# A change to a kernel

A Trainium2 kernel in Tile. Each change is traced through the code before it is run; then its result is given, and at the end why.

## The inputs

From the reference program:

~~~python
D_MODEL = 1024
BATCH = 1
SEQ = 512
DEPTH = 2
PLE_DIM = 256
N_MIXERS = 2
N_FOX_LAYERS = (DEPTH + 1) // 2
N_DIL_LAYERS = DEPTH // 2
FOX_HEADS = 16
FOX_HEAD_DIM = D_MODEL // FOX_HEADS
FOX_WIDTH = FOX_HEADS * FOX_HEAD_DIM
FOX_IN = 4 * FOX_WIDTH + FOX_HEADS
QUERY_BLOCK = 128
FORGET_BIAS_CENTER = 2.0
DIL_PATTERN = ((128, 1), (512, 4), (2048, 16))
DIL_GROUPS = len(DIL_PATTERN)
DIL_HEADS_PER_GROUP = 8
DIL_HEAD_DIM = D_MODEL // DIL_HEADS_PER_GROUP
DIL_HEADS = DIL_GROUPS * DIL_HEADS_PER_GROUP
DIL_QKV = DIL_HEADS * DIL_HEAD_DIM
DIL_WIDTH = DIL_HEADS_PER_GROUP * DIL_HEAD_DIM
DIL_IN = 3 * DIL_QKV + DIL_WIDTH
ALIBI_MAX_EXP = 8.0
RMS_EPS = 1e-6
kernel_name = "fox_dilated_hybrid_trunk"
_drawn_inputs = setup_inputs
def setup_inputs(seed: int = 0) -> dict:
    key = jax.random.key(seed)
    ks = jax.random.split(key, 14)
    f32 = jnp.float32
    nrm = lambda k, shape, fan_in: jax.random.normal(k, shape, f32) * fan_in ** -0.5
    return {
        "x": jax.random.normal(ks[0], (BATCH, SEQ, D_MODEL), f32),
        "p": jax.random.normal(ks[1], (DEPTH, BATCH, SEQ, PLE_DIM), f32),
        "fox_norm": 1.0 + 0.02 * jax.random.normal(ks[2], (N_FOX_LAYERS, D_MODEL), f32),
        "fox_w_in": nrm(ks[3], (N_FOX_LAYERS, D_MODEL, FOX_IN), D_MODEL),
        "fox_b_f": FORGET_BIAS_CENTER + 0.5 * jax.random.normal(ks[4], (N_FOX_LAYERS, FOX_HEADS), f32),
        "fox_w_out": nrm(ks[5], (N_FOX_LAYERS, FOX_WIDTH, D_MODEL), FOX_WIDTH),
        "dil_norm": 1.0 + 0.02 * jax.random.normal(ks[6], (N_DIL_LAYERS, D_MODEL), f32),
        "dil_w_in": nrm(ks[7], (N_DIL_LAYERS, D_MODEL, DIL_IN), D_MODEL),
        "dil_w_out": nrm(ks[8], (N_DIL_LAYERS, DIL_WIDTH, D_MODEL), DIL_WIDTH),
        "ple_w_up": nrm(ks[9], (DEPTH, PLE_DIM, D_MODEL), PLE_DIM),
        "ple_w_gate": nrm(ks[10], (DEPTH, D_MODEL, D_MODEL), D_MODEL),
        "final_norm": 1.0 + 0.02 * jax.random.normal(ks[11], (D_MODEL,), f32),
    }
def setup_inputs(seed=0):
    import zlib
    import numpy as np
    out = dict(_drawn_inputs(seed))
    spreads = {}
    factors = {'fox_norm': 7.237, 'dil_norm': 8.0, 'final_norm': 2.831}
    for name, (base, spread) in spreads.items():
        noise = np.random.default_rng([zlib.crc32(name.encode()), seed]).standard_normal(out[name].shape)
        drawn = base * np.exp(spread * noise) if base else spread * noise
        out[name] = __import__('jax').numpy.asarray(drawn.astype(out[name].dtype))
    for name, factor in factors.items():
        out[name] = (out[name] * factor).astype(out[name].dtype)
    return out
~~~

## The kernel

This version passes the check below. Parts that the changes do not touch are left out, as marked.

~~~python
from collections import deque
from contextlib import ExitStack
import concourse.bass as bass
import concourse.tile as tile
from concourse import mybir
from concourse._compat import with_exitstack
F32 = mybir.dt.float32
F32R = mybir.dt.float32r
I32 = mybir.dt.int32
AF = mybir.ActivationFunctionType
OP = mybir.AluOpType
PS = bass.MemoryType.PSUM
P, T, D, KT, NB = 128, 512, 1024, 8, 4
# ... lines 14 to 16 left out
def f32(ap):
    return ap.bitcast(F32)
@with_exitstack
def trunk_kernel(ctx, tc, x, p, fox_norm, fox_w_in, fox_b_f, fox_w_out, dil_norm, dil_w_in,
                 dil_w_out, ple_w_up, ple_w_gate, final_norm, out):
    nc = tc.nc
    PE, ACT, DVE, POOL, SP = nc.tensor, nc.scalar, nc.vector, nc.gpsimd, nc.sync
# ... lines 24 to 30 stand in the diff
        return f"{s}_{uid[0]}"
# ... lines 32 to 38 stand in the diff
        def add(self, w, k0, nk, c0, cw, pad=0):
            self.items.append((w, k0, nk, c0, cw, pad))
            return len(self.items) - 1
        def _load(self, i):
            w, k0, nk, c0, cw, pad = self.items[i]
            t = base.tile([P, nk, pad or cw], F32, tag="wraw", bufs=self.RAW, name=nm("wraw"))
            if pad:
                POOL.memset(t, 0.0)
            src = w[k0 * P:(k0 + nk) * P, c0:c0 + cw].rearrange("(k p) c -> p k c", p=P)
            SP.dma_start(t[:, :, :cw], src)
            self.raw[i] = t
        def _split(self, i):
            t = self.raw.pop(i)
            hi = base.tile(list(t.shape), F32R, tag="whi", bufs=self.SPLIT, name=nm("whi"))
            lo = base.tile(list(t.shape), F32R, tag="wlo", bufs=self.SPLIT, name=nm("wlo"))
            ACT.activation(hi, t, AF.Copy)
            DVE.tensor_tensor(lo, t, f32(hi), OP.subtract)
            self.parts[i] = (hi, lo)
        def prefetch(self, n):
            while self.nd < min(n, len(self.items)):
                self._load(self.nd)
                self.nd += 1
        def get(self, i):
            assert i == self.nu, (i, self.nu)
            self.nu += 1
            e = i + 1 + self.EARLY
            while self.ns < min(e, len(self.items)):
                self.prefetch(self.ns + 1)
                self._split(self.ns)
                self.ns += 1
            self.prefetch(i + 1 + self.AHEAD)
            return self.parts.pop(i)
    ws = Stream()
    fw, dw = fox_w_in[0], dil_w_in[0]
    def tok_granules(w, c0, nk=KT):
# ... lines 74 to 79 stand in the diff
    g_q, g_k, g_z = [], [], []
    for i in range(8):
        g_q.append(feat_granule(fw, i * P))
# ... lines 83 to 89 stand in the diff
    for hf in range(2):
        for g in range(3):
            g_dv[hf, g] = tok_granules(dw, 6144 + g * 1024 + hf * 512)
        for j in range(4 * hf, 4 * hf + 4):
            for g in range(3):
                g_dq[j, g] = feat_granule(dw, g * 1024 + j * P)
                g_dk[j, g] = feat_granule(dw, 3072 + g * 1024 + j * P)
            g_dz[j] = feat_granule(dw, 9216 + j * P)
    g_do = [tok_granules(dil_w_out[0], c * 512) for c in range(2)]
    g_g1 = [tok_granules(ple_w_gate[1], c * 512) for c in range(2)]
    class Side:
        def __init__(self):
            self.q, self.t, self.gens = deque(), 0, deque()
        def push(self, fn, lag=0):
            self.q.append((self.t + lag, fn))
        def tick(self, n=1.0):
            self.t += 1
            while self.q and self.q[0][0] <= self.t:
                self.q.popleft()[1]()
        def flush(self):
# ... lines 110 to 146 stand in the diff
        return a[:, k, :].rearrange("p (i r) -> p i r", r=4)[:, :, r]
    flip = [0]
    def feature_rows(act, granule, evac):
        wh, wl = ws.get(granule)
        t = bank(flip[0])
        flip[0] ^= 1
        for k in range(KT):
            xh, xl = act[0][:, k, :], act[1][:, k, :]
            PE.matmul(t, wh[:, k, :], xh, start=(k == 0), stop=False)
            PE.matmul(t, wh[:, k, :], xl, start=False, stop=False)
            PE.matmul(t, wl[:, k, :], xh, start=False, stop=(k == KT - 1))
            if k % 2 == 1:
                if k == KT - 1:
                    evac(t)
                yield
    def split_out(hi, lo, src):
# ... lines 163 to 170 stand in the diff
                           pattern=[[-1, P]], channel_multiplier=1)
    def act_pair(name):
        hi = base.tile([P, KT, T], F32R, tag="acthi", bufs=2, name=nm(name))
        lo = base.tile([P, KT, T], F32R, tag="actlo", bufs=2, name=nm(name))
        return hi, lo
    tb = [0]
    def transpose_to(act, k0, b, src):
        t = bank(4 + tb[0])
        tb[0] ^= 1
        for i in range(4):
            PE.transpose(t[:, i * P:(i + 1) * P], src[:, i * P:(i + 1) * P], ident)
        tv = t.rearrange("p (k n) -> p k n", k=4)
        split_out(act[0][:, k0:k0 + 4, b * P:(b + 1) * P],
                  act[1][:, k0:k0 + 4, b * P:(b + 1) * P], tv)
    def load_gain(g, pool, name):
        t = pool.tile([P, D], F32, tag="gain", bufs=1, name=nm(name))
        ACT.dma_start(t, bass.AP(tensor=g.tensor, offset=g.offset, ap=[[0, P], [1, D]]))
        return t
    def rstd_of(pool, ss):
# ... lines 190 to 195 stand in the diff
        for _ in range(3):
            DVE.scalar_tensor_tensor(t, y, xh, y, OP.mult, OP.mult)
            DVE.scalar_tensor_tensor(y, t, 1.5, y, OP.add, OP.mult)
# ... lines 199 to 218 stand in the diff
            for c in range(2):
                square_sum(sp, xs[b][:, c * 512:(c + 1) * 512], ss[:, c:c + 1])
            rstd = rstd_of(sp, ss)
# ... lines 222 to 242 stand in the diff
    POOL.affine_select(out=wide[:, 384:512], in_=wide[:, 384:512], compare_op=OP.is_ge, fill=BIG,
                       base=0, pattern=[[-1, P]], channel_multiplier=1)
    q1, q2, k1, k2 = ([fp.tile([P, T], F32R, name=f"{n}{s}") for s in "ab"]
                      for n in ("q1", "q2", "k1", "k2"))
    for s in range(2):
        o = 64 * (1 - s)
        DVE.memset(f32(q2[s])[o:o + 64], 0.0)
# ... lines 250 to 260 stand in the diff
    def f_evac(t):
        with tc.tile_pool(name="gate", bufs=1) as gp:
            u, e, w, l = (gp.tile([16, T], F32, name=nm("f")) for _ in range(4))
            ACT.activation(u, t[:16], AF.Identity, bias=bf)
            DVE.scalar_tensor_tensor(e, u, -1.0, u, OP.mult, OP.max)
            ACT.activation(e, e, AF.Exp, scale=-1.0)
            DVE.tensor_scalar(w, e, 1.0, None, OP.add)
            ACT.activation(l, w, AF.Ln)
            DVE.scalar_tensor_tensor(e, w, 1.0, e, OP.subtract, OP.subtract)
            ACT.activation(w, l, AF.Exp, scale=-1.0)
            DVE.tensor_tensor(e, e, w, OP.mult)
            DVE.tensor_tensor(l, l, e, OP.subtract)
            DVE.scalar_tensor_tensor(l, u, 0.0, l, OP.min, OP.subtract)
            DVE.tensor_tensor_scan(u, l, l, 0.0, OP.add, OP.bypass)
            ACT.activation(cc[:16], u, AF.Copy)
            DVE.tensor_tensor(cc[64:80], u, f32(cc[:16]), OP.subtract)
            ACT.preload_act_table_set("exp_and_others")
    drive(feature_rows(xnT, g_f, f_evac))
    drive(token_rows(xnT, range(4), g_v[1], blk, v_evac(1)))
    def q_evac(t):
        for s in range(2):
            a, o = 64 * s, 64 * (1 - s)
# ... lines 283 to 308 stand in the diff
            st["p"].append(pt)
            off = 0
            for b in range(NB):
                n = (b + 1) * P
                t = bank(2 + b % 2)
                nn = max(n, 256)
                PE.matmul(t[:, :nn], q1[s][:, b * P:(b + 1) * P], k1[s][:, :nn], start=True, stop=False)
                PE.matmul(t[:, :nn], q2[s][:, b * P:(b + 1) * P], k2[s][:, :nn], start=False, stop=True)
                DVE.tensor_tensor_reduce(out=pt[:, off:off + n], in0=t[:, :n], in1=wide[:, 512 - n:],
                                         scale=1.0, scalar=3e38, op0=OP.add, op1=OP.min,
# ... lines 319 to 333 stand in the diff
        for s in range(2):
            pt = st["p"][s]
            for grp in ((0,), (1,), (2, 3)):
                t = bank(4 + tb[0])
                tb[0] ^= 1
                n = 0
                for kb in grp:
                    for qb in range(kb, NB):
                        o = qb * (qb + 1) // 2 * P + kb * P
# ... lines 343 to 353 stand in the diff
                q0 = min(kb, 2) * P
# ... lines 355 to 470 stand in the diff
    POOL.affine_select(out=m0, in_=m0, compare_op=OP.is_ge, fill=BIG, base=P, pattern=[[-1, 256]],
                       channel_multiplier=1)
    POOL.affine_select(out=m0, in_=m0, compare_op=OP.is_ge, fill=BIG, base=0, pattern=[[1, 256]],
                       channel_multiplier=-1)
    POOL.iota(d1, pattern=[[-4, P]], base=0, channel_multiplier=4, allow_small_or_imprecise_dtypes=True)
    POOL.memset(m1, 0.0)
    POOL.affine_select(out=m1, in_=m1, compare_op=OP.is_ge, fill=BIG, base=0, pattern=[[-1, P]],
                       channel_multiplier=1)
    POOL.memset(m2, BIG)
    for n in range(32):
        POOL.affine_select(out=m2, in_=m2, compare_op=OP.not_equal, fill=0.0, base=-4 * n,
                           pattern=[[-1, P]], channel_multiplier=1)
    slope = lambda g, j: 2.0 ** (-8.0 * (g * 8 + j + 1) / 24)
    scale = 128 ** -0.5
    ozT2 = act_pair("ozT2")
    st_dram = {}
    def dil_scores(j, st):
        bias0 = dp.tile([P, 256], F32, tag="bias0", bufs=1, name=nm("bias0"))
        bias1 = dp.tile([P, 256], F32, tag="bias1", bufs=1, name=nm("bias1"))
        DVE.scalar_tensor_tensor(bias0, d0, slope(0, j), m0, OP.mult, OP.add)
        DVE.scalar_tensor_tensor(bias1[:, :P], d1, slope(1, j), m1, OP.mult, OP.add)
# ... lines 492 to 499 stand in the diff
            t = bank(2 + h)
            for b in (2 * h, 2 * h + 1):
                c0 = P if b == 0 else 0
                o = (b % 2) * 256
                PE.matmul(t[:, o + c0:o + 256], q[0][:, b * P:(b + 1) * P],
                          k[0][:, max(b - 1, 0) * P:(b + 1) * P], start=True, stop=True)
            for b in (2 * h, 2 * h + 1):
                c0 = P if b == 0 else 0
# ... lines 508 to 516 stand in the diff
            for r in (2 * h, 2 * h + 1):
                for g in (1, 2):
                    o = (r % 2) * 256 + (g - 1) * P
                    PE.matmul(t[:, o:o + P], q[g][:, r, :], k[g][:, r, :], start=True, stop=True)
            for r in (2 * h, 2 * h + 1):
# ... lines 522 to 551 stand in the diff
        for b in range(NB):
            c0 = P if b == 0 else 0
            DVE.tensor_scalar(p0[:, b, c0:], p0[:, b, c0:], w[:, 0, b:b + 1], None, OP.mult)
        for r in range(NB):
            DVE.tensor_scalar(p1[:, r, :], p1[:, r, :], w[:, 0, 4 + r:5 + r], None, OP.mult)
        yield
        yield
        pt0 = dp.tile([P, 8, P], F32, tag="pt0", bufs=1, name=nm("pt0"))
        pt1 = dp.tile([P, 8, P], F32, tag="pt1", bufs=1, name=nm("pt1"))
        for pp, pt, lo in ((p0, pt0, 1), (p1, pt1, 0)):
            for h in range(2):
                t = bank(4 + tb[0])
                tb[0] ^= 1
                first = lo if h == 0 else 0
                for n in range(first, 4):
                    m = 4 * h + n
                    PE.transpose(t[:, n * P:(n + 1) * P], pp[:, m // 2, (m % 2) * P:(m % 2 + 1) * P], ident)
                src = t[:, first * P:].rearrange("p (n q) -> p n q", q=P)
# ... lines 570 to 573 left out
                yield
        o0, o1 = bank(6), bank(7)
        for b in range(NB):
            cs = slice(b * P, (b + 1) * P)
            if b > 0:
                PE.matmul(o0[:, cs], v[0][:, b - 1, jc:jc + P], pt0[:, 2 * b, :], start=True, stop=False)
            PE.matmul(o0[:, cs], v[0][:, b, jc:jc + P], pt0[:, 2 * b + 1, :], start=(b == 0), stop=True)
        yield
        for r in range(NB):
            cs = slice(r * P, (r + 1) * P)
            for g in (1, 2):
                PE.matmul(o1[:, cs], v[g][:, r, jc:jc + P], pt1[:, 2 * r + g - 1, :],
                          start=(g == 1), stop=(g == 2))
        u = dp.tile([P, T], F32, tag="u", bufs=2, name=nm("u"))
        ACT.activation(u.rearrange("p (i r) -> p r i", r=4), o1.rearrange("p (r i) -> p r i", r=4), AF.Copy)
        DVE.tensor_tensor(u, o0, u, OP.add)
# ... lines 590 to 597 stand in the diff
        for g in range(3):
            def dv_evac(b, t, g=g, v=v):
                if b % 2:
# ... lines 601 to 610 stand in the diff
                for nme, gr, sc in (("q", g_dq, -scale), ("k", g_dk, 1.0)):
                    shape = [P, T] if g == 0 else [P, 4, P]
                    d = dp.tile(shape, F32, tag=f"{nme}{g}", bufs=1, name=nm(nme))
                    st[nme].append(d)
# ... lines 615 to 638 stand in the diff
def kernel(**inputs):
    import numpy as _np
    import concourse.bacc as _bacc
    import concourse.tile as _tile
    from concourse import mybir as _mybir
    from concourse.bass_utils import run_bass_kernel_spmd as _run
    nc = _bacc.Bacc("TRN2", target_bir_lowering=False, num_devices=1)
    arrays, args = {}, []
    for name in _INS:
        a = _np.ascontiguousarray(inputs[name])
        arrays[f"in_{name}_dram"] = a
        args.append(nc.dram_tensor(f"in_{name}_dram", a.shape, _mybir.dt.from_np(a.dtype), kind="ExternalInput").ap())
    for i, (shape, dtype) in enumerate(_OUTS):
        dt = _mybir.dt.from_np(_np.dtype(dtype))
        args.append(nc.dram_tensor(f"out_{i}_dram", shape, dt, kind="ExternalOutput").ap())
# ... lines 654 to 658 left out
~~~

## The check

Each version is built for the chip and then run in the instruction-level simulator with its race detector on. The run must end, and the outputs must be finite and agree with the reference within bounds. A version can fail by a data race, a semaphore race, a deadlock, NaN or inf, wrong values, a read of memory that it has not written, or a refusal by the build. The simulator fills memory that was never written with NaN and refuses most reads of bytes that still belong to an earlier tile. Tile gives a tile its slot at its first write; tiles of one tag take their slots in the order in which the code first writes them, while other ready work may be reordered; a deadlock over slots is found when the kernel is built.

## Change 1, to the kernel above

~~~diff
--- before.py
+++ after.py
@@ -24,7 +24,6 @@
     base = ctx.enter_context(tc.tile_pool(name="base", bufs=1))
     ps = ctx.enter_context(tc.tile_pool(name="ps", bufs=1, space=PS))
     dram = ctx.enter_context(tc.tile_pool(name="dram", bufs=1, space=bass.MemoryType.DRAM))
-    ctx.enter_context(tc.manual_schedule())
     uid = [0]
     def nm(s):
         uid[0] += 1
@@ -32,7 +31,7 @@
     def bank(i):
         return ps.tile([P, 512], F32, tag=f"bank{i}", bufs=1, name=nm("ps"))
     class Stream:
-        RAW, SPLIT, AHEAD, EARLY = 3, 3, 3, 1
+        RAW, SPLIT, AHEAD, EARLY = 3, 5, 3, 1
         def __init__(self):
             self.items, self.raw, self.parts = [], {}, {}
             self.nd = self.ns = self.nu = 0
@@ -74,6 +73,7 @@
         return [ws.add(w, k, 2, c0, 512) for k in range(0, nk, 2)]
     def feat_granule(w, c0):
         return ws.add(w, 0, KT, c0, P)
+    g_up0 = [ws.add(ple_w_up[0], 0, 2, c * 512, 512) for c in range(2)]
     g_v = [tok_granules(fw, 2048)]
     g_f = ws.add(fw, 0, KT, 4096, 16, pad=P)
     g_v.append(tok_granules(fw, 2560))
@@ -83,7 +83,6 @@
         g_k.append(feat_granule(fw, 1024 + i * P))
         g_z.append(feat_granule(fw, 3072 + i * P))
     g_fo = [tok_granules(fox_w_out[0], c * 512) for c in range(2)]
-    g_up0 = [ws.add(ple_w_up[0], 0, 2, c * 512, 512) for c in range(2)]
     g_g0 = [tok_granules(ple_w_gate[0], c * 512) for c in range(2)]
     g_up1 = [ws.add(ple_w_up[1], 0, 2, c * 512, 512) for c in range(2)]
     g_dv, g_dq, g_dk, g_dz = {}, {}, {}, {}
@@ -110,37 +109,51 @@
             while self.q:
                 self.q.popleft()[1]()
     side = Side()
-    def drive(main, gen=None, rate=1.0):
-        acc = 0.0
-        for _ in main:
+    chain = deque()
+    def step(n=1):
+        for _ in range(n):
+            while chain:
+                try:
+                    next(chain[0])
+                    break
+                except StopIteration:
+                    chain.popleft()
+    def drive(main, steps=1):
+        for i, _ in enumerate(main):
             side.tick()
-            if gen is not None:
-                acc += rate
-                while acc >= 1.0:
-                    acc -= 1.0
-                    next(gen, None)
-    def finish(gen):
-        for _ in gen:
-            pass
-    def token_rows(act, banks, granules, lhs, evac, group=1, nk=KT):
+            step(steps if isinstance(steps, int) else steps[i])
+    def finish():
+        while chain:
+            step()
+    def token_rows(act, banks, granules, lhs, evac, group=1, nk=KT, halves=False):
         tiles = [None] * NB
         ng = len(granules)
         for g0 in range(0, ng, group):
-            parts = [(gi, *ws.get(granules[gi])) for gi in range(g0, g0 + group)]
+            parts = {}
             for b in range(NB):
                 if tiles[b] is None:
                     tiles[b] = bank(banks[b])
-                for gi, wh, wl in parts:
-                    for kk in range(2):
-                        k = 2 * gi + kk
-                        xh, xl = lhs(act[0], k, b), lhs(act[1], k, b)
-                        first, last = k == 0, k == nk - 1
-                        PE.matmul(tiles[b], xh, wh[:, kk, :], start=first, stop=False)
-                        PE.matmul(tiles[b], xh, wl[:, kk, :], start=False, stop=False)
-                        PE.matmul(tiles[b], xl, wh[:, kk, :], start=False, stop=last)
-                if g0 + group == ng:
-                    evac(b, tiles[b])
-                yield
+                end = g0 + group >= ng
+                cols = ((0, 256), (256, 512)) if halves and b == NB - 1 and end else ((0, 512),)
+                for c0, c1 in cols:
+                    for gi in range(g0, min(g0 + group, ng)):
+                        if gi not in parts:
+                            parts[gi] = ws.get(granules[gi])
+                        wh, wl = parts[gi]
+                        o = tiles[b][:, c0:c1]
+                        for kk in range(2):
+                            k = 2 * gi + kk
+                            xh, xl = lhs(act[0], k, b), lhs(act[1], k, b)
+                            first, last = k == 0, k == nk - 1
+                            PE.matmul(o, xh, wh[:, kk, c0:c1], start=first, stop=False)
+                            PE.matmul(o, xh, wl[:, kk, c0:c1], start=False, stop=False)
+                            PE.matmul(o, xl, wh[:, kk, c0:c1], start=False, stop=last)
+                        if gi == ng - 1:
+                            if len(cols) > 1:
+                                evac(b, o, c0, c1)
+                            else:
+                                evac(b, o)
+                        yield
     def blk(a, k, b):
         return a[:, k, b * P:(b + 1) * P]
     def residue(a, k, r):
@@ -163,8 +176,6 @@
         ACT.activation(hi, src, AF.Copy)
         DVE.tensor_tensor(lo, src, f32(hi), OP.subtract)
     ident = base.tile([P, P], F32, name="ident")
-    dist = base.tile([P, 256], F32, name="dist")
-    tmp0 = base.tile([P, 256], F32, name="tmp0")
     def consts():
         POOL.memset(ident, 0.0)
         POOL.affine_select(out=ident, in_=ident, compare_op=OP.not_equal, fill=1.0, base=0,
@@ -190,6 +201,8 @@
         w = pool.tile([P, 4], F32, tag="rstd", bufs=4, name=nm("rstd"))
         ms, xh, y, t = (w[:, i:i + 1] for i in range(4))
         DVE.tensor_tensor(ms, ss[:, 0:1], ss[:, 1:2], OP.add)
+        for i in range(2, ss.shape[1]):
+            DVE.tensor_tensor(ms, ms, ss[:, i:i + 1], OP.add)
         DVE.tensor_scalar(ms, ms, 1.0 / D, EPS, OP.mult, OP.add)
         DVE.tensor_scalar(xh, ms, -0.5, None, OP.mult)
         DVE.tensor_scalar(y.bitcast(I32), ms.bitcast(I32), -0.5, 1597463007.0, OP.mult, OP.add)
@@ -199,20 +212,44 @@
         return y
     def square_sum(pool, src, acc):
         j = pool.tile([P, 512], F32, tag="junk", bufs=1, name=nm("junk"))
-        ACT.activation(j, src, AF.Square, accum_out=acc)
+        ACT.activation(j[:, :src.shape[1]], src, AF.Square, accum_out=acc)
     fox = ExitStack()
     vp = fox.enter_context(tc.tile_pool(name="foxv", bufs=1))
     xnT = act_pair("xnT")
+    up_dram = [[dram.tile([P, D], F32, name=f"up{l}_dram{b}") for b in range(NB)] for l in range(2)]
+    h_dram = [dram.tile([P, D], F32, name=f"h_dram{b}") for b in range(NB)]
+    def load_p(L, pool):
+        pin = pool.tile([P, NB, 256], F32, tag="pin", bufs=1, name=nm("pin"))
+        for b in range(NB):
+            SP.dma_start(pin[:, b, :], p[L, 0, b * P:(b + 1) * P, :])
+        return pin
+    def up_rows(L, pool, pin, granules):
+        pT = [pool.tile([P, 2, T], F32R, tag=f"pT{i}", bufs=1, name=nm("pT")) for i in range(2)]
+        for k in range(2):
+            t = bank(4 + tb[0])
+            tb[0] ^= 1
+            for b in range(NB):
+                PE.transpose(t[:, b * P:(b + 1) * P], pin[:, b, k * P:(k + 1) * P], ident)
+            split_out(pT[0][:, k, :], pT[1][:, k, :], t)
+        for c in range(2):
+            def evac(b, t):
+                u = pool.tile([P, 512], F32, tag="upo", bufs=3, name=nm("upo"))
+                ACT.activation(u, t, AF.Copy, scale=0.5)
+                SP.dma_start(up_dram[L][b][:, c * 512:(c + 1) * 512], u)
+            yield from token_rows(pT, range(4), [granules[c]], blk, evac, nk=2)
     with tc.tile_pool(name="start", bufs=1) as sp:
-        xs = []
-        for b in range(NB):
-            t = sp.tile([P, D], F32, tag="x", bufs=4, name=nm("x"))
-            ACT.dma_start(t, x[0, b * P:(b + 1) * P, :])
-            xs.append(t)
-            if b == 0:
-                gain = load_gain(fox_norm, sp, "gain")
-                ws.prefetch(2)
         consts()
+        pin = load_p(0, sp)
+        ws.prefetch(1)
+        xs = [sp.tile([P, D], F32, tag="x", bufs=4, name=nm("x")) for _ in range(NB)]
+        def load_x(b):
+            SP.dma_start(xs[b], x[0, b * P:(b + 1) * P, :])
+        load_x(0)
+        ws.prefetch(2)
+        load_x(1)
+        gain = load_gain(fox_norm, sp, "gain")
+        load_x(2)
+        load_x(3)
         ACT.preload_act_table_set("natural_log_exp_and_others")
         def start_block(b):
             ss = sp.tile([P, 2], F32, tag="ss", bufs=2, name=nm("ss"))
@@ -222,21 +259,22 @@
             xn = sp.tile([P, D], F32, tag="xn", bufs=2, name=nm("xn"))
             DVE.scalar_tensor_tensor(xn, xs[b], rstd, gain, OP.mult, OP.mult)
             for c in range(2):
-                transpose_to(xnT, 4 * c, b, xn[:, c * 512:(c + 1) * 512])
-        start_block(0)
+                side.push(lambda c=c: transpose_to(xnT, 4 * c, b, xn[:, c * 512:(c + 1) * 512]), 1)
         v_hi = vp.tile([P, NB, D], F32R, name="v_hi")
         v_lo = vp.tile([P, NB, D], F32R, name="v_lo")
         def v_evac(c):
             def f(b, t):
                 split_out(v_hi[:, b, c * 512:(c + 1) * 512], v_lo[:, b, c * 512:(c + 1) * 512], t)
             return f
-        n = 0
-        for _ in token_rows(xnT, range(4), g_v[0], blk, v_evac(0), group=2):
-            n += 1
-            if n < NB:
-                start_block(n)
-            else:
-                side.tick()
+        for n, _ in enumerate(up_rows(0, sp, pin, g_up0)):
+            side.tick()
+            if n in (4, 7):
+                start_block((n - 4) // 3)
+        side.flush()
+        for n, _ in enumerate(token_rows(xnT, range(4), g_v[0], blk, v_evac(0), group=4)):
+            side.tick()
+            if n in (1, 4):
+                start_block(2 + (n - 1) // 3)
     fp = fox.enter_context(tc.tile_pool(name="fox", bufs=1))
     wide = fp.tile([P, 512], F32, name="wide")
     DVE.memset(wide, 0.0)
@@ -250,11 +288,9 @@
         DVE.memset(f32(q2[s])[o:o + 2], 1.0)
         DVE.memset(f32(k2[s])[o:o + 64], 0.0)
     PTN = 1408
-    pth = [fp.tile([P, PTN], F32R, name=f"pth{s}") for s in range(2)]
-    ptl = [fp.tile([P, PTN], F32R, name=f"ptl{s}") for s in range(2)]
-    for s in range(2):
-        DVE.memset(f32(pth[s])[:, 1152:1280], 0.0)
-        DVE.memset(f32(ptl[s])[:, 1152:1280], 0.0)
+    pth, ptl = (fp.tile([P, PTN], F32R, name=n) for n in ("pth", "ptl"))
+    DVE.memset(f32(pth)[:, 1152:1280], 0.0)
+    DVE.memset(f32(ptl)[:, 1152:1280], 0.0)
     bf = fp.tile([16, 1], F32, name="bf")
     ACT.dma_start(bf, fox_b_f.rearrange("o h -> h o"))
     cc = fp.tile([P, T], F32R, name="cc")
@@ -283,26 +319,29 @@
             ACT.activation(q1[s][a:a + 64], t[a:a + 64], AF.Copy, scale=-0.125)
             DVE.scalar_tensor_tensor(q1[s][o:o + 64], t[a:a + 64], -0.125, f32(q1[s])[a:a + 64],
                                      OP.mult, OP.subtract)
-            DVE.tensor_copy(q2[s][a:a + 64], f32(q1[s])[a:a + 64])
-    def k_evac(i):
+            ACT.activation(q2[s][a:a + 64], t[a:a + 64], AF.Copy, scale=-0.125)
+    def c_rows(i):
+        for s in range(2):
+            o = 64 * (1 - s)
+            POOL.dma_start(k2[s][o:o + 2], cc.rearrange("(s p) n -> s p n", s=2)[:, 2 * i + s, :])
+    def k_evac(t):
+        for s in range(2):
+            a, o = 64 * s, 64 * (1 - s)
+            ACT.activation(k1[s][a:a + 64], t[a:a + 64], AF.Copy)
+            DVE.tensor_tensor(k2[s][a:a + 64], t[a:a + 64], f32(k1[s])[a:a + 64], OP.subtract)
+            ACT.activation(k1[s][o:o + 64], t[a:a + 64], AF.Copy)
+    def silu2_evac(dst):
         def f(t):
-            for s in range(2):
-                a, o = 64 * s, 64 * (1 - s)
-                POOL.dma_start(k2[s][o:o + 2],
-                               cc.rearrange("(s p) n -> s p n", s=2)[:, 2 * i + s, :])
-                ACT.activation(k1[s][a:a + 64], t[a:a + 64], AF.Copy)
-                DVE.tensor_tensor(k2[s][a:a + 64], t[a:a + 64], f32(k1[s])[a:a + 64], OP.subtract)
-                DVE.tensor_copy(k1[s][o:o + 64], f32(k1[s])[a:a + 64])
-        return f
-    def silu2_evac(pool, dst):
-        def f(t):
-            th = pool.tile([P, T], F32, tag="th", bufs=1, name=nm("th"))
-            ACT.activation(th, t, AF.Tanh, scale=0.5)
-            DVE.scalar_tensor_tensor(dst, th, 1.0, t, OP.add, OP.mult)
+            ACT.activation(dst, t, AF.Tanh, scale=0.5)
+            DVE.scalar_tensor_tensor(dst, dst, 1.0, t, OP.add, OP.mult)
         return f
     ozT = act_pair("ozT")
     def fox_scores(st):
-        st["p"], st["l"] = [], []
+        st["p"] = []
+        late = deque()
+        def normalize(w, b, pr):
+            DVE.reciprocal(w[:, 8 + b:9 + b], w[:, 4 + b:5 + b])
+            DVE.tensor_scalar(pr, pr, w[:, 8 + b:9 + b], None, OP.mult)
         for s in range(2):
             pt = fp.tile([P, 1280], F32, tag="prob", bufs=2, name=nm("prob"))
             w = fp.tile([P, 12], F32, tag="fstat", bufs=4, name=nm("fstat"))
@@ -319,15 +358,14 @@
                                          accum_out=w[:, b:b + 1])
                 ACT.activation(pt[:, off:off + n], pt[:, off:off + n], AF.Exp, scale=-1.0,
                                bias=w[:, b:b + 1], accum_out=w[:, 4 + b:5 + b])
+                while len(late) > 1:
+                    late.popleft()()
+                late.append(lambda w=w, b=b, pr=pt[:, off:off + n]: normalize(w, b, pr))
                 off += n
                 if b > 0:
                     yield
-            DVE.reciprocal(w[:, 8:12], w[:, 4:8])
-            off = 0
-            for b in range(NB):
-                n = (b + 1) * P
-                DVE.tensor_scalar(pt[:, off:off + n], pt[:, off:off + n], w[:, 8 + b:9 + b], None, OP.mult)
-                off += n
+        while late:
+            late.popleft()()
     PTO = (0, 512, 896, 1152)
     def fox_values(i, st, sz):
         oz = fp.tile([P, T], F32, tag="oz", bufs=1, name=nm("oz"))
@@ -343,11 +381,11 @@
                         PE.transpose(t[:, n:n + P], pt[:, o:o + P], ident)
                         n += P
                 if grp == (2, 3):
-                    split_out(pth[s][:, 896:1152], ptl[s][:, 896:1152], t[:, :256])
-                    split_out(pth[s][:, 1280:1408], ptl[s][:, 1280:1408], t[:, 256:384])
+                    split_out(pth[:, 896:1152], ptl[:, 896:1152], t[:, :256])
+                    split_out(pth[:, 1280:1408], ptl[:, 1280:1408], t[:, 256:384])
                 else:
                     o = PTO[grp[0]]
-                    split_out(pth[s][:, o:o + n], ptl[s][:, o:o + n], t[:, :n])
+                    split_out(pth[:, o:o + n], ptl[:, o:o + n], t[:, :n])
                 yield
             ot = bank(6 + s)
             for kb in range(NB):
@@ -355,116 +393,85 @@
                 n = T - q0
                 o = PTO[kb]
                 vh, vl = (v[:, kb, i * P:(i + 1) * P] for v in (v_hi, v_lo))
-                PE.matmul(ot[:, q0:], vh, pth[s][:, o:o + n], start=(kb == 0), stop=False)
-                PE.matmul(ot[:, q0:], vh, ptl[s][:, o:o + n], start=False, stop=False)
-                PE.matmul(ot[:, q0:], vl, pth[s][:, o:o + n], start=False, stop=(kb == NB - 1))
+                PE.matmul(ot[:, q0:], vh, pth[:, o:o + n], start=(kb == 0), stop=False)
+                PE.matmul(ot[:, q0:], vh, ptl[:, o:o + n], start=False, stop=False)
+                PE.matmul(ot[:, q0:], vl, pth[:, o:o + n], start=False, stop=(kb == NB - 1))
             a = 64 * s
             DVE.scalar_tensor_tensor(oz[a:a + 64], ot[a:a + 64], 0.5, sz[a:a + 64], OP.mult, OP.mult)
+            if s == 1:
+                split_out(ozT[0][:, i, :], ozT[1][:, i, :], oz)
             yield
-        split_out(ozT[0][:, i, :], ozT[1][:, i, :], oz)
-        yield
-    tail = None
+    c_rows(0)
     for i in range(8):
-        drive(feature_rows(xnT, g_q[i], q_evac), tail)
-        drive(feature_rows(xnT, g_k[i], k_evac(i)), tail, 1.25)
-        if tail is not None:
-            finish(tail)
+        drive(feature_rows(xnT, g_q[i], q_evac), (2, 1, 1, 1))
+        if i > 0:
+            c_rows(i)
+        drive(feature_rows(xnT, g_k[i], k_evac), 1)
         st = {}
-        sc = fox_scores(st)
         sz = fp.tile([P, T], F32, tag="sz", bufs=2, name=nm("sz"))
-        drive(feature_rows(xnT, g_z[i], silu2_evac(fp, sz)), sc, 1.5)
-        finish(sc)
-        tail = fox_values(i, st, sz)
-    def mid_layer(L, act, g_out, g_up, g_gate, resid, prev_tail, prev_stack, nxt, g_next=None,
-                  up_from=None):
-        st = {"open": True}
+        chain.extend((fox_scores(st), fox_values(i, st, sz)))
+        drive(feature_rows(xnT, g_z[i], silu2_evac(sz)), (1 if i else 0, 1, 2, 1))
+    def mid_layer(L, act, g_out, g_gate, resid, prev, g_next, done, halves=False):
         env = {}
         def open_mid():
-            prev_stack.close()
-            mp = env["pool"] = ctx_mid.enter_context(tc.tile_pool(name=f"mid{L}", bufs=1))
+            finish()
+            prev.close()
+            mp = env["pool"] = mid.enter_context(tc.tile_pool(name=f"mid{L}", bufs=1))
             env["h"] = mp.tile([P, NB, D], F32, name=nm("h"))
             env["up"] = mp.tile([P, NB, D], F32, name=nm("up"))
-            env["xr"] = []
             for b in range(NB):
-                t = mp.tile([P, D], F32, tag="xr", bufs=4, name=nm("xr"))
-                SP.dma_start(t, resid(b))
-                env["xr"].append(t)
+                SP.dma_start(env["h"][:, b, :], resid(b))
+            for b in range(NB):
+                SP.dma_start(env["up"][:, b, :], up_dram[L][b])
             env["hT"] = act_pair("hT")
-            if up_from is not None:
-                for b in range(NB):
-                    SP.dma_start(env["up"][:, b, :], up_from[b])
+            env["gain"] = load_gain(g_next, mp, "gain")
+            env["ss"] = mp.tile([P, NB, 3], F32, name=nm("ss"))
         def out_evac(c):
             def f(b, t):
-                if "pool" not in env:
-                    finish(prev_tail)
+                if not env:
                     open_mid()
-                s = slice(c * 512, (c + 1) * 512)
-                DVE.tensor_tensor(env["h"][:, b, s], t, env["xr"][b][:, s], OP.add)
-                side.push(lambda: transpose_to(env["hT"], 4 * c, b, env["h"][:, b, s]), 2)
+                h = env["h"][:, b, c * 512:(c + 1) * 512]
+                DVE.tensor_tensor(h, t, h, OP.add)
+                side.push(lambda: transpose_to(env["hT"], 4 * c, b, h), 2)
             return f
-        drive(token_rows(act, range(4), g_out[0], blk, out_evac(0)), prev_tail, 1.25)
+        drive(token_rows(act, range(4), g_out[0], blk, out_evac(0)), [1] * 11 + [100] + [1] * 4)
         drive(token_rows(act, range(4), g_out[1], blk, out_evac(1)))
-        mp, h, up, hT = env["pool"], env["h"], env["up"], env["hT"]
-        if g_up is not None:
-            drive(up_rows(L, mp, g_up, up, None))
-        gain = load_gain(g_next, mp, "gain")
-        ss = mp.tile([P, NB, 2], F32, name=nm("ss"))
+        mp, h, up, hT, ss = (env[n] for n in ("pool", "h", "up", "hT", "ss"))
         def gate_evac(c):
-            def f(b, t):
-                s = slice(c * 512, (c + 1) * 512)
-                th = mp.tile([P, 512], F32, tag="th", bufs=2, name=nm("th"))
+            def f(b, t, c0=0, c1=512):
+                s = slice(c * 512 + c0, c * 512 + c1)
+                th = mp.tile([P, 512], F32, tag="th", bufs=3, name=nm("th"))[:, :c1 - c0]
                 ACT.activation(th, t, AF.Tanh, scale=0.5)
                 DVE.scalar_tensor_tensor(th, th, 1.0, up[:, b, s], OP.add, OP.mult)
                 DVE.tensor_tensor(h[:, b, s], h[:, b, s], th, OP.add)
-                square_sum(mp, h[:, b, s], ss[:, b, c:c + 1])
-                if c == 1:
-                    nxt(b, mp, h, ss[:, b, :], gain)
+                n = c + (c0 > 0)
+                square_sum(mp, h[:, b, s], ss[:, b, n:n + 1])
+                if halves and b == NB - 1:
+                    DVE.tensor_tensor(h[:, b, s], h[:, b, s], env["gain"][:, s], OP.mult)
+                if s.stop == D:
+                    done(b, mp, h, ss[:, b, :n + 1], env["gain"])
             return f
         drive(token_rows(hT, range(4), g_gate[0], blk, gate_evac(0)))
-        drive(token_rows(hT, range(4), g_gate[1], blk, gate_evac(1)))
-    def up_rows(L, pool, granules, dst, spill):
-        pT = [pool.tile([P, 2, T], F32R, tag=f"pT{i}", bufs=1, name=nm("pT")) for i in range(2)]
-        pin = pool.tile([P, NB, 256], F32, tag="pin", bufs=1, name=nm("pin"))
-        SP.dma_start(pin, p[L, 0].rearrange("(b p) c -> p b c", p=P))
-        for k in range(2):
-            t = bank(4 + tb[0])
-            tb[0] ^= 1
-            for b in range(NB):
-                PE.transpose(t[:, b * P:(b + 1) * P], pin[:, b, k * P:(k + 1) * P], ident)
-            split_out(pT[0][:, k, :], pT[1][:, k, :], t)
+        drive(token_rows(hT, range(4), g_gate[1], blk, gate_evac(1), group=4, halves=halves))
+        return mp
+    xn2T = []
+    def to_dil(b, mp, h, ss, gain):
+        if b == 0:
+            xn2T.append(act_pair("xn2T"))
+        SP.dma_start(h_dram[b], h[:, b, :])
+        rstd = rstd_of(mp, ss)
+        xn = mp.tile([P, D], F32, tag="xn", bufs=2, name=nm("xn"))
+        DVE.scalar_tensor_tensor(xn, h[:, b, :], rstd, gain, OP.mult, OP.mult)
         for c in range(2):
-            def evac(b, t):
-                s = slice(c * 512, (c + 1) * 512)
-                ACT.activation(dst[:, b, s], t, AF.Copy, scale=0.5)
-                if spill is not None and c == 1:
-                    SP.dma_start(spill[b], dst[:, b, :])
-            yield from token_rows(pT, (0, 1, 2, 3), [granules[c]], blk, evac, nk=2)
-    h_dram = [dram.tile([P, D], F32, name=f"h_dram{b}") for b in range(NB)]
-    up_dram = [dram.tile([P, D], F32, name=f"up_dram{b}") for b in range(NB)]
-    ctx_mid = ExitStack()
-    xn2 = {}
-    def to_dil(b, mp, h, ss, gain):
-        def f():
-            if b == 0:
-                xn2["T"] = act_pair("xn2T")
-            rstd = rstd_of(mp, ss)
-            xn = mp.tile([P, D], F32, tag="xn", bufs=2, name=nm("xn"))
-            DVE.scalar_tensor_tensor(xn, h[:, b, :], rstd, gain, OP.mult, OP.mult)
-            SP.dma_start(h_dram[b], h[:, b, :])
-            xn2[b] = xn
-            for c in range(2):
-                side.push(lambda c=c: transpose_to(xn2["T"], 4 * c, b, xn[:, c * 512:(c + 1) * 512]), 2)
-        side.push(f, 1)
-        xn2["pool"], xn2["h"] = mp, h
-    mid_layer(0, ozT, g_fo, g_up0, g_g0, lambda b: x[0, b * P:(b + 1) * P, :], tail, fox,
-              to_dil, g_next=dil_norm)
-    up1 = xn2["pool"].tile([P, NB, D], F32, tag="up1", bufs=1, name="up1")
-    drive(up_rows(1, xn2["pool"], g_up1, up1, up_dram))
+            side.push(lambda c=c: transpose_to(xn2T[0], 4 * c, b, xn[:, c * 512:(c + 1) * 512]), 3)
+    mid = ExitStack()
+    mp = mid_layer(0, ozT, g_fo, g_g0, lambda b: x[0, b * P:(b + 1) * P, :], fox, dil_norm, to_dil)
+    drive(up_rows(1, mp, load_p(1, mp), g_up1))
     side.flush()
-    ctx_mid.close()
+    mid.close()
     dil = ExitStack()
     dp = dil.enter_context(tc.tile_pool(name="dil", bufs=1))
-    xT = xn2["T"]
+    xT = xn2T[0]
     d0, m0, d1, m1, m2 = (dp.tile([P, n], F32, name=f"dm{i}") for i, n in enumerate((256, 256, P, P, P)))
     POOL.iota(d0, pattern=[[-1, 256]], base=P, channel_multiplier=1, allow_small_or_imprecise_dtypes=True)
     POOL.memset(m0, 0.0)
@@ -492,8 +499,8 @@
         DVE.scalar_tensor_tensor(bias1[:, P:], d1, slope(2, j), m2, OP.mult, OP.add)
         p0 = dp.tile([P, NB, 256], F32, tag="p0", bufs=2, name=nm("p0"))
         p1 = dp.tile([P, NB, 256], F32, tag="p1", bufs=2, name=nm("p1"))
-        own = dp.tile([P, 2, 8], F32, tag="own", bufs=2, name=nm("own"))
-        oth = dp.tile([P, 2, 8], F32, tag="oth", bufs=2, name=nm("oth"))
+        own = dp.tile([P, 8, 2], F32, tag="own", bufs=2, name=nm("own"))
+        oth = dp.tile([P, 8, 2], F32, tag="oth", bufs=2, name=nm("oth"))
         st.update(p0=p0, p1=p1, own=own, oth=oth)
         q, k = st["q"], st["k"]
         for h in range(2):
@@ -508,9 +515,9 @@
                 o = (b % 2) * 256
                 DVE.tensor_tensor_reduce(out=p0[:, b, c0:], in0=t[:, o + c0:o + 256], in1=bias0[:, c0:],
                                          scale=1.0, scalar=3e38, op0=OP.add, op1=OP.min,
-                                         accum_out=own[:, 0, b:b + 1])
+                                         accum_out=own[:, b, 0:1])
                 ACT.activation(p0[:, b, c0:], p0[:, b, c0:], AF.Exp, scale=-1.0,
-                               bias=own[:, 0, b:b + 1], accum_out=own[:, 1, b:b + 1])
+                               bias=own[:, b, 0:1], accum_out=own[:, b, 1:2])
             yield
         for h in range(2):
             t = bank(2 + h)
@@ -522,30 +529,28 @@
                 o = (r % 2) * 256
                 DVE.tensor_tensor_reduce(out=p1[:, r, :], in0=t[:, o:o + 256], in1=bias1,
                                          scale=1.0, scalar=3e38, op0=OP.add, op1=OP.min,
-                                         accum_out=own[:, 0, 4 + r:5 + r])
+                                         accum_out=own[:, 4 + r, 0:1])
                 ACT.activation(p1[:, r, :], p1[:, r, :], AF.Exp, scale=-1.0,
-                               bias=own[:, 0, 4 + r:5 + r], accum_out=own[:, 1, 4 + r:5 + r])
+                               bias=own[:, 4 + r, 0:1], accum_out=own[:, 4 + r, 1:2])
             yield
-        da = dram.tile([2, T], F32, tag="sta", bufs=2, name=nm("sta"))
-        db = dram.tile([2, T], F32, tag="stb", bufs=2, name=nm("stb"))
-        for s in range(2):
-            POOL.dma_start(da[s].rearrange("(b p) -> p b", p=P), own[:, s, 0:4])
-            POOL.dma_start(db[s].rearrange("(i r) -> i r", r=4), own[:, s, 4:8])
-        for s in range(2):
-            POOL.dma_start(oth[:, s, 0:4], db[s].rearrange("(b p) -> p b", p=P))
-            POOL.dma_start(oth[:, s, 4:8], da[s].rearrange("(i r) -> i r", r=4))
+        da = dram.tile([T, 2], F32, tag="sta", bufs=2, name=nm("sta"))
+        db = dram.tile([T, 2], F32, tag="stb", bufs=2, name=nm("stb"))
+        SP.dma_start(da.rearrange("(b p) s -> p b s", p=P), own[:, 0:4, :])
+        SP.dma_start(db.rearrange("(i r) s -> i r s", r=4), own[:, 4:8, :])
+        POOL.dma_start(oth[:, 4:8, :], da.rearrange("(i r) s -> i r s", r=4))
+        POOL.dma_start(oth[:, 0:4, :], db.rearrange("(b p) s -> p b s", p=P))
     def dil_values(j, st, sz):
-        for _ in range(6):
+        for _ in range(4):
             yield
         own, oth, p0, p1, v = st["own"], st["oth"], st["p0"], st["p1"], st["v"]
         jc = (j % 4) * P
         w = dp.tile([P, 4, 8], F32, tag="alpha", bufs=2, name=nm("alpha"))
-        DVE.tensor_tensor(w[:, 2, :], own[:, 0, :], oth[:, 0, :], OP.min)
-        DVE.tensor_tensor(w[:, 0, :], w[:, 2, :], own[:, 0, :], OP.subtract)
-        DVE.tensor_tensor(w[:, 1, :], w[:, 2, :], oth[:, 0, :], OP.subtract)
+        DVE.tensor_tensor(w[:, 2, :], own[:, :, 0], oth[:, :, 0], OP.min)
+        DVE.tensor_tensor(w[:, 0, :], w[:, 2, :], own[:, :, 0], OP.subtract)
+        DVE.tensor_tensor(w[:, 1, :], w[:, 2, :], oth[:, :, 0], OP.subtract)
         ACT.activation(w[:, 0:2, :], w[:, 0:2, :], AF.Exp)
-        DVE.tensor_tensor(w[:, 2, :], w[:, 0, :], own[:, 1, :], OP.mult)
-        DVE.tensor_tensor(w[:, 3, :], w[:, 1, :], oth[:, 1, :], OP.mult)
+        DVE.tensor_tensor(w[:, 2, :], w[:, 0, :], own[:, :, 1], OP.mult)
+        DVE.tensor_tensor(w[:, 3, :], w[:, 1, :], oth[:, :, 1], OP.mult)
         DVE.tensor_tensor(w[:, 2, :], w[:, 2, :], w[:, 3, :], OP.add)
         DVE.reciprocal(w[:, 3, :], w[:, 2, :])
         DVE.tensor_tensor(w[:, 0, :], w[:, 0, :], w[:, 3, :], OP.mult)
@@ -590,8 +595,6 @@
         DVE.scalar_tensor_tensor(u, u, 0.5, sz, OP.mult, OP.mult)
         split_out(ozT2[0][:, j, :], ozT2[1][:, j, :], u)
         yield
-    tail = None
-    v = None
     for hf in range(2):
         v = [dp.tile([P, NB, 512], F32, tag=f"v{g}", bufs=(2 if g == 0 else 1), name=nm("v"))
              for g in range(3)]
@@ -601,10 +604,7 @@
                     ACT.activation(v[g][:, b, :], t, AF.Copy)
                 else:
                     DVE.tensor_copy(v[g][:, b, :], t)
-            drive(token_rows(xT, range(4), g_dv[hf, g], blk if g == 0 else residue, dv_evac), tail)
-            if tail is not None and g == 0:
-                finish(tail)
-                tail = None
+            drive(token_rows(xT, range(4), g_dv[hf, g], blk if g == 0 else residue, dv_evac))
         for j in range(4 * hf, 4 * hf + 4):
             st = {"q": [], "k": [], "v": v}
             for g in range(3):
@@ -615,24 +615,27 @@
                     def qk_evac(t, d=d, g=g, sc=sc):
                         src = t if g == 0 else t.rearrange("p (i r) -> p r i", r=4)
                         ACT.activation(d, src, AF.Copy, scale=sc)
-                    drive(feature_rows(xT, gr[j, g], qk_evac), tail)
-            if tail is not None:
-                finish(tail)
+                    drive(feature_rows(xT, gr[j, g], qk_evac))
+            finish()
             sz = dp.tile([P, T], F32, tag="sz", bufs=2, name=nm("sz"))
-            sc_gen = dil_scores(j, st)
-            drive(feature_rows(xT, g_dz[j], silu2_evac(dp, sz)), sc_gen)
-            finish(sc_gen)
-            tail = dil_values(j, st, sz)
+            chain.extend((dil_scores(j, st), dil_values(j, st, sz)))
+            drive(feature_rows(xT, g_dz[j], silu2_evac(sz)), (0, 1, 1, 1))
     def to_out(b, mp, h, ss, gain):
         rstd = rstd_of(mp, ss)
         o = mp.tile([P, D], F32, tag="o", bufs=2, name=nm("o"))
-        DVE.scalar_tensor_tensor(o, h[:, b, :], rstd, gain, OP.mult, OP.mult)
-        SP.dma_start(out[0, b * P:(b + 1) * P, :], o)
-    ctx_mid = ExitStack()
-    mid_layer(1, ozT2, g_do, None, g_g1, lambda b: h_dram[b], tail, dil, to_out,
-              g_next=final_norm, up_from=up_dram)
+        dst = out[0, b * P:(b + 1) * P, :]
+        if b == NB - 1:
+            DVE.tensor_scalar(o[:, :512], h[:, b, :512], rstd, None, OP.mult)
+            ACT.activation(o[:, 512:], h[:, b, 512:], AF.Copy, scale=rstd)
+            SP.dma_start(dst[:, :512], o[:, :512])
+            ACT.dma_start(dst[:, 512:], o[:, 512:])
+        else:
+            DVE.scalar_tensor_tensor(o, h[:, b, :], rstd, gain, OP.mult, OP.mult)
+            SP.dma_start(dst, o)
+    mid = ExitStack()
+    mid_layer(1, ozT2, g_do, g_g1, lambda b: h_dram[b], dil, final_norm, to_out, halves=True)
     side.flush()
-    ctx_mid.close()
+    mid.close()
 _INS = ['x', 'p', 'fox_norm', 'fox_w_in', 'fox_b_f', 'fox_w_out', 'dil_norm', 'dil_w_in', 'dil_w_out',
         'ple_w_up', 'ple_w_gate', 'final_norm']
 _OUTS = [((1, 512, 1024), 'float32')]
~~~

### Trace

1. The hunks in order.
 - `manual_schedule` goes. `SPLIT` goes 3 to 5. `g_up0` moves to the head of the stream.
 - `drive`/`finish` become a shared `chain` with `step`. `token_rows` fetches lazily and gains `halves`. `dist` and `tmp0` go.
 - `rstd_of` sums extra columns. `up_rows` now spills to `up_dram[L]`, and the start block is re-timed.
 - Fox: single `pth`/`ptl`, ACT copies in the evacs, `c_rows`, late normalization, new step counts.
 - `mid_layer`: residual loaded into `h`, `ss` three wide, halves, new `to_dil`.
 - Dilated: `own`/`oth` are [P,8,2], stats go by SP then POOL, the finish after `g == 0` goes. `to_out` splits its last block.

2. Stream order. `get` asserts `i == self.nu`. Adds run up0 (0,1), v0 (2..5), f (6), v1, then q/k/z per i, fo, g0, up1. Uses run `up_rows(0)`, `g_v[0]`, `g_f`, `g_v[1]`, the loop, `g_fo`, `g_g0`, `g_up1`. They match.

3. Do `whi`/`wlo` deadlock with `group=4`? At b=0, `get` of granules i..i+3 splits up to i+4 through `EARLY = 1`. Four are held and one is early: exactly 5 slots. Raw: after get(i), loads reach i+3 and splits i+1, so two unsplit tiles share 3 slots. Each `_split` is written ahead of the load that needs its slot, so code order has no cycle.

4. Start. `up_rows(0)` yields 2*4=8 times. `start_block(0)` runs at n=4, `start_block(1)` at n=7, then `side.flush()`. The `g_v[0]` pass yields b-major: b=0 is n 0..3, b=1 4..7, b=2 8..11. Block 2 starts at n=1 and transposes at tick n=2; block 3 at n=4 and n=5. Is any `xnT` block read before it is written? Blocks 2 and 3 are first read at n=8 and n=12. No callback outlives `sp`. `ident` comes from `consts()`, called first.

5. Fox chain. `fox_scores` yields 2*3=6 and `fox_values` 2*4=8. Steps: z(0) gives 0+1+2+1=4; later z gives 5, q 5, k 4. Could `q_evac` of i+1 overwrite q1/q2 before scores(i) has issued? z leaves four score yields done for i=0. For i>0 its first step finishes the old values and the other four go to scores. The two steps after the next q's first yield issue scores 5 and 6. `q_evac` comes before the fourth yield, and `c_rows`/`k_evac` later still, so every reader precedes its overwriter.

6. Operands. `q2[a]` now repeats the scaled ACT rounding that made `q1[a]`; `k1[o]` repeats the rounding of `k1[a]`. Values stay equal. `c_rows` fills the two bias rows after the zero memset, and `cc` rows 0..15 and 64..79 are written by `f_evac`. `normalize` binds w, b and pr as defaults, runs after its Exp, and the closing `while late` drains it before `fox_values` reads.

7. One `pth` for both s. s=0 matmuls precede the s=1 `split_out` in code, a hazard Tile tracks. kb=3 reads 1152..1408: zeros at 1152..1280 are touched by neither split, which cover 896..1152 and 1280..1408.

8. `mid_layer` entry. Scores(7) still has two yields when `token_rows` starts. Its banks are 2 and 3; would `tiles[2]` collide with bufs=1? Yields 0 and 1 use banks 0 and 1, and the two steps after them issue the last scores, b=2 in bank 2 and b=3 in bank 3. Then `tiles[2]` is opened. The step list has 11+1+4=16 entries for 16 yields; entry 11 drains everything, so `ozT[:,7]` is written before granule 3 (index 12) reads it. `open_mid` then closes an idle pool.

9. `h` and `up`. `h` is DMA-filled, then `t + h` in place. Transposes are lagged 2: the last one (b=3, c=1) fires after gate yield 0, while its hT part, k 4..7 at b=3, is first read in the third granule round, and `h` changes from index 12. `up_dram[0]` and `up_dram[1]` have both column halves written before `open_mid` reads them.

10. Halves. For b=3 the column loop is outside gi, so columns 0..256 finish k=0..7 before the second `start=True` clears the bank's bits; the Trainium skill's PSUM page says that clears bits and not data. The first half's data survives, and bank-level tracking orders the evac with the next matmul. `n` takes 0, 1, 2; ss is [P,4,3] and `rstd_of` adds column 2. Is the gain applied twice at b=3? `h` is multiplied after `square_sum`, once per range, and `to_out` for b=3 applies only rstd. Once. ACT Copy with a per-partition scale fits the affine on the ScalarE page.

11. `to_dil`. The lag is 3 and a block takes four yields, so each `xn` is transposed before the next evac; xn has 2 slots. The b=3 ones fire in `up_rows(1)`, then a flush. xn2T takes ozT's slot, last read in `g_out[1]`.

12. Dilated chain. Scores yield 4, values 4+2+4+1+1=12. z gives (0,1,1,1)=3, the next drive's first step issues the last score part in bank 3 before `tiles[3]` opens or `qk_evac` writes q0. At hf=1, are v1/v2 (bufs=1) rewritten under values(3)? The g=0 pass gives 16 steps and the 13 remaining yields end inside it; v1 is first written at g=1, index 12. It closes by count.

13. Stats. `own[:,0:4,:]` [P,4,2] goes to "(b p) s -> p b s"; `oth[:,4:8]` reads the same `da` as "(i r) s". Pairs stay together, every element of oth is written. SP writes and POOL reads DRAM tiles, so the queue gives no order; the tracked tile dependence supplies the completion wait.

14. SBUF peak in `f_evac`. Base: 12288+40960+65536+512=119296. foxv 32768. fox: 2048+16384+11264+32+2048+10240+256+4096+2048=48416. gate 8192. Total 208672 against about 208 KiB, about 4,100 free. Dilated is 83968+119296=203264. Both fit; lines 14 to 16 are unprinted.

15. Without `manual_schedule`, reordering obeys tracked dependences and code-ordered first writes. Steps 3, 5, 8, 11 and 12 show code order itself has no slot cycle.

16. Weighing: no fault found. The riskiest new access is the interleaving of the chain's bank 2/3 and v1/v2 uses with `token_rows`, closed by `[1] * 11 + [100] + [1] * 4` and the 16 steps of the g=0 pass. The forecast is a pass, with residual risk in the freed scheduling and the tight space.

Verdict before the run: it passes the check (chance of passing: 83 in 100).

### Result

The version passed the check.

## Why change 1 passed

A near version read memory that it had not written, or went out of bounds:

~~~text
RuntimeError: Attempt to read data for sbuf tensor ozT2_521_3556 (id: 326) accessed memory that's potentially conflicting with
  - hT_400_2767 (line 184, id: 238)
~~~

From that version to this one:

~~~diff
--- before.py
+++ after.py
@@ -435,5 +435,5 @@
                 side.push(lambda: transpose_to(env["hT"], 4 * c, b, h), 2)
             return f
-        drive(token_rows(act, range(4), g_out[0], blk, out_evac(0)))
+        drive(token_rows(act, range(4), g_out[0], blk, out_evac(0)), [1] * 11 + [100] + [1] * 4)
         drive(token_rows(act, range(4), g_out[1], blk, out_evac(1)))
         mp, h, up, hT, ss = (env[n] for n in ("pool", "h", "up", "hT", "ss"))
~~~

The easiest place to break is `drive(token_rows(act, range(4), g_out[0], blk, out_evac(0)), ...)` in layer 1. Entering it, `dil_scores(7)` has 1 yield left and `dil_values(7)` has 12. The `split_out` that fills `ozT2[..][:, 7, :]` is emitted just before the last of these, so on the 13th step.

With the default `steps=1`, the 13th step comes after index 12. The index 12 matmuls (granule 3, k = 6 and 7, b = 0) are already emitted and read `ozT2[:, 7]`. The `finish()` in `open_mid` comes too late as well, since `out_evac` runs after those matmuls.

Here `[1] * 11 + [100] + [1] * 4` drains the chain after index 11.

The near message matches. Pairs under `acthi`/`actlo` alternate over two slots: `xnT`, `ozT`, `hT`, `xn2T`, `ozT2`. So the unwritten column of `ozT2` still holds layer 0's `hT`, the tensor named. Layer 0 has only 2 + 8 = 10 steps left and is safe even at one step per yield.

The deciding rule comes from the code and the message: a read emitted ahead of its write gets no dependency on that write.

On a chip. No chip run of this version is shown, and a pass in the simulator leaves that open.

The trace in hindsight. The forecast was right. Step 8 decided it, seeing that entry 11 drains the chain before index 12 reads column 7. It argued this only for `ozT`, where 10 steps would have finished anyway. Step 12 counted the 13 remaining yields but applied them only to `v1`/`v2`, never to `ozT2[:, 7]`.

Step 16 is true as far as it goes but names the lesser risk. The first two entries of `[1] * 11 + [100] + [1] * 4` order the banks, as the default step would, and the 16 default steps of the g=0 pass cover `v1`/`v2`. What the list adds over the default is the 100, which protects `ozT2[:, 7]`, and step 16 does not name that access.

The result settles the space doubt of step 14 and the freed-scheduling doubt of step 15 for the simulator. Step 14 noted that lines 14 to 16 are unprinted.

To carry over. When a generator is interleaved with the loop that consumes its output, count its remaining yields for every caller and check that its last write is emitted before the first matmul that reads it, not merely before the evacuation callback.
